# A change to a kernel

A Trainium2 kernel in Tile. Each change is traced through the code before it is run; then its result is given, and at the end why.

## The inputs

From the reference program:

~~~python
D_MODEL = 1024
BATCH = 1
SEQ = 512
DEPTH = 1
CHUNK = 64
LEFT_CHUNKS = 8
BAND = (LEFT_CHUNKS + 1) * CHUNK
N_HEADS = 8
HEAD_DIM = 64
ATTN_W = N_HEADS * HEAD_DIM
CONV_W = D_MODEL // 2
CONV_K = 3
MAX_REL_PAST = 256
NUM_REL = (CHUNK - 1) + MAX_REL_PAST + 1
PLE_DIM = 256
N_GROUPS = 4
EXPERTS_PER_GROUP = 8
N_EXPERTS = N_GROUPS * EXPERTS_PER_GROUP
TOP_K = 2
D_EXPERT = 512
BLK = 128
EPS = 1e-6
IN_WIDTHS = [ATTN_W, ATTN_W, ATTN_W, CONV_W, CONV_W, CONV_W, D_MODEL, D_MODEL]
IN_TOTAL = sum(IN_WIDTHS)
SPLITS = [int(v) for v in np.cumsum(IN_WIDTHS)[:-1]]
DEPTH_2 = 2
N_META = 16
N_A_LAYERS = DEPTH_2 // 2
N_B_LAYERS = DEPTH_2 - N_A_LAYERS
POOL_WINDOWS = (2, 4, 8, 16)
N_POOL_GROUPS = len(POOL_WINDOWS)
POOL_GROUP_DIM = D_MODEL // N_POOL_GROUPS
N_Q_HEADS = D_MODEL // HEAD_DIM
N_KV_HEADS = max(1, N_Q_HEADS // 8)
GROUP = N_Q_HEADS // N_KV_HEADS
ATTN_DIM = N_Q_HEADS * HEAD_DIM
KV_DIM = N_KV_HEADS * HEAD_DIM
WINDOW = 128
BLOCK = 128
N_BUCKETS = 32
def setup_inputs(seed=0):
    out = dict(first_inputs(seed))
    for name, value in second_inputs(seed + 1).items():
        if name != "x":
            out[name + "_2"] = value
    return out
def setup_inputs(seed=0):
    import zlib
    import numpy as np
    out = dict(_drawn_inputs(seed))
    spreads = {}
    factors = {'g_q': 6.283,
     'g_k': 4.637,
     'b_group': 41.143,
     'b_router': 3.684,
     'g_ple': 30.944,
     'b_ple_gate': 32.838,
     'b_k_2': 51.991,
     'b_q_2': 5.808,
     'sinks_2': 8.0}
    for name, (base, spread) in spreads.items():
        noise = np.random.default_rng([zlib.crc32(name.encode()), seed]).standard_normal(out[name].shape)
        drawn = base * np.exp(spread * noise) if base else spread * noise
        out[name] = __import__('jax').numpy.asarray(drawn.astype(out[name].dtype))
    for name, factor in factors.items():
        out[name] = (out[name] * factor).astype(out[name].dtype)
    return out
~~~

## The kernel

This version passes the check below. Parts that the changes do not touch are left out, as marked.

~~~python
import math
from collections import deque
from contextlib import ExitStack
import numpy as np
import concourse.bass as bass
import concourse.tile as tile
from concourse import mybir
from concourse.masks import make_identity
F32 = mybir.dt.float32
F32R = mybir.dt.float32r
F16 = mybir.dt.float16
BF16 = mybir.dt.bfloat16
I32 = mybir.dt.int32
AF = mybir.ActivationFunctionType
OP = mybir.AluOpType
AX = mybir.AxisListType
P = 128
D = 1024
S = 512
NT = S // P
KC = D // P
EPS = 1e-6
NEG = -1e30
N_META = 16
L2 = S + N_META
HALF = L2 // 2
D_FF = 2816
FC = D_FF // P
N_E = 32
U = 2048
SL = 64
WIDE = {"wide": 6, "wide2": 2}
TURN = 2
# ... lines 34 to 39 stand in the diff
def bcast(ap, n):
    return bass.AP(tensor=ap.tensor, offset=ap.offset, ap=[[0, n]] + [list(x) for x in ap.ap])
class Rows:
    def __init__(self, net, ats):
        self.net, self.nc, self.ats = net, net.nc, ats
    def choose(self, j):
        n = len(self.ats)
        if j == 0:
            self.one = self.net.picks.tile([P, NT, 2, SL], F32, tag="one", name="one", bufs=2)[:, :, :n]
        self.nc.vector.tensor_tensor(self.one[:, :, j], self.net.slot[:, None, :].to_broadcast([P, NT, SL]),
                                     self.ats[j][:, :, None].to_broadcast([P, NT, SL]), OP.is_equal)
    def gather(self, k0):
        n = len(self.ats)
        if k0 % 4 == 0:
            self.ps = self.net.tmp()[:, :4 * n * SL].rearrange("p (k a) -> p k a", k=4)
        for k in range(k0, k0 + 2):
            for t in range(NT):
                self.nc.tensor.matmul(self.ps[:, k % 4], self.net.n2[t][:, k * P:(k + 1) * P],
                                      self.one[:, t].rearrange("p j s -> p (j s)"), start=t == 0, stop=t == NT - 1)
    def split(self, k0):
        n = len(self.ats)
        if k0 == 0:
            self.x = self.net.pw.tile([P, 2, KC, 2 * SL], F32R, tag="xT", name="xT", bufs=2)[:, :n]
        x = self.x[:, :, k0:k0 + 4].rearrange("p j k a -> p k j a")
        self.net.split(x[:, :, :, :SL], x[:, :, :, SL:], self.ps.rearrange("p k (j s) -> p k j s", j=n))
class Block:
    def __init__(self, net, pool, rows, j, si, y2):
        self.net, self.nc, self.pool = net, net.nc, pool
        self.rows, self.j, self.si, self.y2 = rows, j, si, y2
        self.ps, self.sb, self.py = [None, None], [None, None], None
    def mm(self, i, k0, w, n=4):
        if k0 == 0:
            self.ps[i] = self.net.acc()
        for r in range(n):
            for k, x in enumerate(w(r)):
                kc = k0 + r
                self.nc.tensor.matmul(self.ps[i], self.rows.x[:, self.j, kc], x, start=kc + k == 0, stop=kc == KC - 1 and k == 1)
    def evac(self, i):
        sb = self.sb[i] = self.pool.tile([P, 4, P], F32, tag="gu", name="gu")
        self.nc.scalar.copy(sb.rearrange("q fc p -> q p fc"), self.ps[i].rearrange("q (p fc) -> q p fc", fc=4))
    def fold(self, i):
        if i == 0:
            self.pt = self.net.tmp()
        for fc in range(4):
            c0 = 256 * i + SL * fc
            self.nc.tensor.matmul(self.pt[:, c0:c0 + SL], self.sb[i][:, fc], self.net.sel, start=True, stop=True)
    def silu(self):
        self.hd = self.pool.tile([P, 256], F32, tag="hd", name="hd")
        self.nc.scalar.activation(self.hd, self.pt[:, 0:256], AF.Silu)
    def mult(self):
        self.nc.vector.tensor_tensor(self.hd, self.pt[:, 256:512], self.hd, OP.mult)
# ... lines 91 to 98 stand in the diff
                for k, x in enumerate(w(fc - f0, slice(512 * hf, 512 * hf + 512))):
                    self.nc.tensor.matmul(self.py[hf], self.hT[:, fc], x, start=fc + k == 0, stop=fc == 3 and k == 1)
    def add(self):
        self.ys = self.pool.tile([SL, D], F32, tag="ys", name="ys")
        for hf in range(2):
            y = self.ys[:, 512 * hf:512 * hf + 512]
            self.nc.scalar.copy(y, self.py[hf][SL:, :])
            self.nc.vector.tensor_tensor(y, self.py[hf][:SL, :], y, OP.add)
    def scatter(self):
        return self.nc.gpsimd.indirect_dma_start(
            out=self.y2, out_offset=bass.IndirectOffsetOnAxis(ap=self.si(), axis=0), in_=self.ys, in_offset=None,
            bounds_check=2 * S - 1, oob_is_err=False)
class Net:
    def __init__(self, ctx, tc, a):
        self.ctx, self.tc, self.nc, self.a = ctx, tc, tc.nc, a
        nc = self.nc
        pool = lambda name, bufs, **k: ctx.enter_context(tc.tile_pool(name=name, bufs=bufs, **k))
        self.const = pool("const", 1)
        self.small = pool("small", 4)
        self.ps = pool("ps", 1, space=bass.MemoryType.PSUM)
        self.dram = pool("scratch", 1, space=bass.MemoryType.DRAM)
        self.wp = pool("wp", 1)
        self.keep = pool("keep", 1, reuse_waits="tile")
        self.front = ExitStack()
        self.wide = self.front.enter_context(tc.tile_pool(name="wide", bufs=1, reuse_waits="tile"))
        self.n_ = 0
        self.wr, self.wn, self.raw_wide, self.cut_wide = 0, 0, (0,), (0,)
        c = self.const
        self.ident = c.tile([P, P], F32, name="ident")
        make_identity(nc, self.ident)
        self.mhalf = c.tile([P, 8], F32, name="mhalf")
        nc.gpsimd.memset(self.mhalf, -0.5)
        self.eps = c.tile([P, 8], F32, name="eps")
        nc.gpsimd.memset(self.eps, EPS)
        self.h = self.rows()
    def rows(self):
        x = []
        for _ in range(2):
            self.n_ += 1
            y = self.keep.tile([P, 2 * D], F32, tag="h", bufs=2, name=f"h{self.n_}")
            x += [y[:, :D], y[:, D:]]
        return x
    def acc(self, name="acc"):
        self.n_ += 1
        return self.ps.tile([P, 512], F32, tag="acc", bufs=6, name=f"{name}{self.n_}")
    def tmp(self, name="tmp"):
        self.n_ += 1
        return self.ps.tile([P, 512], F32, tag="tmp", bufs=2, name=f"{name}{self.n_}")
    def load(self, src, shape):
        ra, rb = shape
        assert ra * rb <= U
        self.n_ += 1
        at = self.raw_wide[self.wr % len(self.raw_wide)]
        if at == 1:
            raw = self.slab8()
        elif at == 2:
            raw = self.keep.tile([P, 4 * L2], F32, tag="y", bufs=2, name=f"raw{self.n_}")
        elif at == 3:
            raw = self.keep.tile([P, 2 * D], F32, tag="h", bufs=2, name=f"raw{self.n_}")
        else:
            raw = self.wp.tile([P, U], F32, tag="raw", bufs=2, name=f"raw{self.n_}")
        raw = raw[:, :ra * rb]
        self.wr += 1
        self.nc.sync.dma_start(raw.rearrange("p (a b) -> p a b", a=ra), src)
        step = min(ra, U // 2 // rb)
        return raw, shape, step, [None] * -(-ra // step)
    def slab8(self, tag="wide"):
        self.n_ += 1
        return self.wide.tile([P, U], F32, tag=tag, bufs=WIDE[tag], name=f"{tag}{self.n_}")
    def pair(self, tag="wide"):
        return [self.slab8(tag).bitcast(F32R).rearrange("p (a b) -> p a b", a=4) for _ in range(2)]
    def conv(self, w, i):
        raw, (ra, rb), step, parts = w
        k = min(step, ra - i * step)
        self.n_ += 1
        if self.cut_wide[self.wn % len(self.cut_wide)]:
            x = self.slab8("wide2").bitcast(F32R)
            t = [x[:, :U // 2], x[:, U // 2:]]
        else:
            t = [self.wp.tile([P, U // 2], F32R, tag=tag, bufs=4, name=f"{tag}{self.n_}") for tag in ("whi", "wlo")]
# ... lines 179 to 188 left out
    def parts(self, w):
        return lambda r, cs=slice(None): [x[:, r % w[2], cs] for x in w[3][r // w[2]]]
# ... lines 191 to 202 left out
    def rstd(self, ss, rows, n, eps=True, out=None):
        r = self.small.tile([P, 8], F32, tag="rstd", bufs=8, name="rstd")[:rows, :n] if out is None else out
# ... lines 205 to 213 left out
    def gain(self, pool, src, rows=P, tag="gain", bufs=2):
# ... lines 215 to 218 left out
    def to_feature(self, x, rows, to, col):
        nc = self.nc
        for q in range(2):
            ps = self.tmp()
# ... lines 223 to 227 left out
    def mixer(self):
        nc, tc, a = self.nc, self.tc, self.a
        nT2 = [self.pair() for _ in range(2)]
        nT = lambda kc, cs=slice(None): [x[:, kc % 4, cs] for x in nT2[kc // 4]]
# ... lines 232 to 234 left out
        with tc.tile_pool(name="mx_e", bufs=2, reuse_waits="tile") as pe:
# ... lines 236 to 238 left out
            gm = [self.acc() for _ in range(2)]
            for t in range(NT):
# ... lines 241 to 249 left out
                for hf in range(2):
                    cs = slice(512 * hf, 512 * hf + 512)
# ... lines 252 to 255 left out
        at = ExitStack()
# ... lines 257 to 275 left out
        def tok_group(c0, halves=None, first=None):
            ps = [self.acc() for _ in range(NT)]
            for u in range(2):
# ... lines 279 to 281 left out
                for j0 in range(0, 4, n):
                    for t in range(NT):
                        for j in range(j0, j0 + n):
                            kc = 4 * u + j
                            self.mm3(ps[t], nT(kc, slice(t * P, (t + 1) * P)), w(j), kc == 0, kc == KC - 1)
# ... lines 287 to 290 left out
        def qk(j, dst, ps):
            x4 = pa.tile([P, NT, S], F32, tag="PT", name="x4", bufs=1)
            out = []
            for t in range(NT):
# ... lines 295 to 303 left out
                def turn(t=t, x=x):
                    pst = self.tmp()
# ... lines 306 to 314 left out
        for t, ps in enumerate(tok_group(1024, ks)):
            nc.vector.tensor_tensor(vt[:, t], ps, bb[:, 2], OP.add)
        rel = a["rel1"]
        for h in range(8):
# ... lines 319 to 323 left out
            for t in range(NT):
                n = P * (t + 1)
                pss = self.tmp()
# ... lines 327 to 336 left out
                pst = self.tmp()
# ... lines 338 to 341 left out
            pso = self.tmp()
# ... lines 343 to 346 left out
        def feat_group(c0):
            w = self.weight(w_in[:, :, c0:c0 + 256], (8, 256))
            out = []
            for m in range(2):
                ps = self.acc()
                for kc in range(KC):
                    self.mm3(ps, w(kc, slice(m * P, (m + 1) * P)), nT(kc),
# ... lines 354 to 384 left out
        for g in range(4):
# ... lines 386 to 391 left out
            for nm, c0, bc in (("a", 3072, 24), ("c", 4096, 32)):
                w = self.weight(w_in[:, :, c0 + 256 * g:c0 + 256 * (g + 1)], (8, 256))
                for m in range(2):
                    ps = self.acc()
                    for kc in range(KC):
                        self.mm3(ps, w(kc, slice(m * P, (m + 1) * P)), nT(kc),
# ... lines 398 to 402 left out
            for nm, wsrc, src in (("a", w_pa, ya), ("c", w_pc, yc)):
                w = self.weight(wsrc[:, :, 256 * g:256 * (g + 1)], (4, 256))
                for m in range(2):
                    ps = self.acc()
                    for kc in range(4):
                        self.mm3(ps, w(kc, slice(m * P, (m + 1) * P)), [x[:, kc] for x in src],
# ... lines 409 to 413 left out
    def head(self):
# ... lines 415 to 418 left out
        ps = [self.acc() for _ in range(NT)]
# ... lines 420 to 441 left out
    def out_tile(self, t, k0, k1):
        if k0 == 0:
            self.po = self.acc()
# ... lines 445 to 453 left out
    def logit_rows(self, t):
        nT = self.nT[:, t % 2]
        for q in range(2):
            ps = self.tmp()
# ... lines 458 to 461 left out
    def logits(self, t):
        nT = self.nT[:, t % 2]
        ps = self.acc()
# ... lines 465 to 468 left out
    def logits_out(self, t):
        ps = self.acc()
# ... lines 471 to 486 left out
    def embed(self):
        for u in range(2):
            ps = self.acc().rearrange("p (k b) -> p k b", k=2)
# ... lines 490 to 495 left out
        for hf in range(2):
            for t in range(NT):
                ps = self.acc()
# ... lines 499 to 502 left out
    def warm(self, n):
        ps = self.acc()
# ... lines 505 to 510 left out
        before = pe.tile([P, P], BF16, name="before", bufs=1)
        nc.vector.tensor_scalar(before, iof, 0.0, None, op0=OP.is_gt)
        ones = pe.tile([P, P], BF16, name="ones", bufs=1)
        nc.vector.memset(ones, 1.0)
        slot = self.slot = pr.tile([P, SL], F32, name="slot", bufs=1)
        nc.gpsimd.iota(slot, pattern=[[1, SL]], base=1, channel_multiplier=0, allow_small_or_imprecise_dtypes=True)
# ... lines 517 to 519 left out
        tokv = self.tokv = pr.tile([P, 2, NT], F32, name="tokv", bufs=1)
        nc.gpsimd.iota(tokv, pattern=[[S, 2], [P, NT]], base=1, channel_multiplier=1,
                       allow_small_or_imprecise_dtypes=True)
        self.ones, self.before, self.rank = ones, before, rank
    def route(self):
        nc, pe, pr, lg, rank = self.nc, self.rt, self.pr, self.lg, self.rank
        ones, before, slot, tokv = self.ones, self.before, self.slot, self.tokv
        V, G = nc.vector, nc.gpsimd
        T = lambda shape, name: pe.tile([P] + shape, F32, name=name, bufs=1)
        bc = lambda x, n: x[:, :, None].to_broadcast([P, NT, n])
        gl, el = lg[:, :, 0:4], lg[:, :, 4:36]
        gm, w1_ = T([NT], "gm"), T([NT, 4], "w1_")
        em, g1, first = T([NT, N_E], "em"), T([NT, 4], "g1"), T([3, NT], "first")
        oh = self.oh = [pr.tile([P, NT, N_E], F32, name=f"oh{k}", bufs=1) for k in range(2)]
        top = [T([NT], "top0"), T([NT], "top1")]
        mem = pe.tile([P, NT, N_E], BF16, name="mem", bufs=1)
        def pick(ts):
            n = ts.stop - ts.start
            bc = lambda x, m: x[:, ts, None].to_broadcast([P, n, m])
            rk = lambda m: rank[:, None, :m].to_broadcast([P, n, m])
            def first_of(x, to, best, at, m):
                V.tensor_reduce(best[:, ts], x, AX.X, OP.max)
                yield
                if n == 1:
                    V.scalar_tensor_tensor(to, x, best[:, ts], rk(m), op0=OP.is_equal, op1=OP.mult)
                else:
                    V.tensor_tensor(to, x, bc(best, m), OP.is_equal)
                    yield
                    V.tensor_tensor(to, to, rk(m), OP.mult)
                yield
                V.tensor_reduce(at[:, ts], to, AX.X, OP.max)
                yield
                V.tensor_tensor(to, rk(m), bc(at, m), OP.is_equal)
                yield
            g, e = g1[:, ts], em[:, ts]
            yield from first_of(gl[:, ts], g, gm, first[:, 2], 4)
            V.tensor_scalar(g, g, -1.0, -NEG, op0=OP.add, op1=OP.mult)
            yield
            V.tensor_tensor(e.rearrange("p t (g e) -> p t g e", g=4), el[:, ts].rearrange("p t (g e) -> p t g e", g=4),
                            g[:, :, :, None].to_broadcast([P, n, 4, 8]), OP.add)
            yield
            for k in range(2):
                o = oh[k][:, ts]
                yield from first_of(e, o, top[k], first[:, k], N_E)
                if k == 0:
                    V.scalar_tensor_tensor(e, o, NEG, e, op0=OP.mult, op1=OP.add)
                    yield
            V.tensor_tensor(mem[:, ts], oh[0][:, ts], oh[1][:, ts], OP.add)
        chains = [pick(slice(0, 2)), pick(slice(2, 3)), pick(slice(3, 4))]
        def turns(n, k):
            for _ in range(n):
                for x in chains[:k]:
                    next(x, None)
        turns(3, 1)
        turns(10, 2)
        yield
        turns(20, 3)
        pps = self.tmp()
        pv = pps.rearrange("p (a b) -> p a b", b=N_E)
        for t in range(NT):
            for u in range(t + 1):
                nc.tensor.matmul(pv[:, t], before if u == t else ones, mem[:, u], start=u == 0, stop=u == t)
        for u in range(NT):
            nc.tensor.matmul(pv[:, NT], ones, mem[:, u], start=u == 0, stop=u == NT - 1)
        at = self.at = pr.tile([P, NT, N_E], F32, name="at", bufs=1)
        V.scalar_tensor_tensor(at, pv[:, 0:NT], 1.0, mem, op0=OP.add, op1=OP.mult)
        cnt = pe.tile([P, N_E], F32, name="cnt", bufs=1)
        V.tensor_copy(cnt, pv[:, NT])
        self.cnt = cnt
        yield
        vv = pe.tile([P, 2, NT, N_E], F16, name="vv", bufs=1)
        pos = []
        for k in range(2):
            t1 = pe.tile([P, NT, N_E], F32, tag="t1", name="t1")
            G.tensor_tensor(t1, at, oh[k], OP.mult)
            pos.append(T([NT], f"pos{k}"))
            V.tensor_reduce(pos[k], t1, AX.X, OP.add)
            G.tensor_tensor(vv[:, k], oh[k], bc(tokv[:, k], N_E), OP.mult)
        sm = [x.rearrange("p t e -> p (t e)").bitcast(F16).rearrange("p (t s) -> p t s", t=NT) for x in (em, t1)]
        for k in range(2):
            for t in range(NT):
                G.tensor_scalar(sm[k][:, t], slot, pos[k][:, t:t + 1], None, op0=OP.is_equal)
        yield
        ips = self.tmp()
        for k in range(2):
            for t in range(NT):
                nc.tensor.matmul(ips[:SL, :N_E], sm[k][:, t], vv[:, k, t], start=k + t == 0,
                                 stop=k == 1 and t == NT - 1)
        self.si = pr.tile([SL, N_E], I32, name="si", bufs=1)
        self.indices(pe, ips[:SL, :N_E], self.si, N_E)
        yield
        V.tensor_tensor(w1_, gl, bc(gm, 4), OP.subtract)
        nc.scalar.activation(w1_, w1_, AF.Exp)
        den = T([NT], "den")
        V.tensor_reduce(den, w1_, AX.X, OP.add)
        e2, w = T([NT], "e2"), self.w
        V.tensor_tensor(e2, top[1], top[0], OP.subtract)
        nc.scalar.activation(e2, e2, AF.Exp)
        dd = T([NT], "dd")
        V.scalar_tensor_tensor(dd, e2, 1.0, den, op0=OP.add, op1=OP.mult)
        V.reciprocal(w[0], dd)
        V.tensor_tensor(w[1], w[0], e2, OP.mult)
        yield
        ex = self.ex = pr.tile([P, N_E], F32, name="ex", bufs=1)
        ex2 = T([N_E], "ex2")
        G.tensor_scalar(ex, cnt, float(SL), None, op0=OP.is_gt)
        for b in range(2 * SL, S, SL):
            G.tensor_scalar(ex2, cnt, float(b), None, op0=OP.is_gt)
            G.tensor_tensor(ex, ex, ex2, OP.add)
        tot = T([1], "tot")
        V.tensor_reduce(tot, ex, AX.X, OP.add)
        self.toti = pr.tile([P, 1], I32, name="toti", bufs=1)
        V.tensor_copy(self.toti, tot)
    def indices(self, pool, v, si, n):
        V = self.nc.vector
        f = pool.tile([SL, N_E], F32, tag="ixf", name="ixf")[:, :n]
        V.tensor_scalar(f, v, 0.0, 4096.0, op0=OP.is_equal, op1=OP.mult)
        V.scalar_tensor_tensor(si, v, -1.0, f, op0=OP.add, op1=OP.add)
    def moe(self):
        nc, tc, a = self.nc, self.tc, self.a
        pr = self.picks = self.pr
        self.w = [self.const.tile([P, NT], F32, name=f"wch{k}") for k in range(2)]
        y2 = self.dram.tile([2 * S, D], F32, name="y2")
        sel = self.sel = pr.tile([P, SL], F32, name="sel")
        src = {"g": a["w1"], "u": a["w3"], "d": a["w2"]}
        raws, ready = deque(), deque()
        todo = deque(range(6 * N_E))
        def load():
            if todo:
                e, i = divmod(todo.popleft(), 6)
                nm, u = "gud"[i // 2], i % 2
                rows, cols = (KC, 512) if nm in "gu" else (4, D)
                v = src[nm][e].rearrange("(p k) n -> p k n", k=rows)
                raws.append(self.load(v[:, u * rows // 2:(u + 1) * rows // 2], (rows // 2, cols)))
        def conv(i=None):
            if i != 1:
                self.conv(raws[0], 0)
            if i != 0:
                w = raws.popleft()
                self.conv(w, 1)
                load()
                ready.append(self.parts(w))
        with tc.manual_schedule():
            self.route_consts()
            nc.vector.tensor_tensor(sel, self.ident[:, :SL], self.ident[:, SL:], OP.add)
            self.wr, self.wn, self.raw_wide, self.cut_wide = 0, 0, RAW_WIDE, CUT_WIDE
            self.out_tile(0, 0, KC)
            for _ in range(8):
                load()
            conv()
            self.out_tile(1, 0, KC)
            self.logit_rows(0)
            self.out_tile(2, 0, KC)
            self.logit_rows(1)
            self.logits(0)
            load()
            conv()
            self.out_tile(3, 0, KC)
            self.logits_out(0)
            self.logit_rows(2)
            self.logits(1)
            self.logits_out(1)
            self.logits(2)
            self.logits_out(2)
            self.logit_rows(3)
            route = self.route()
            next(route)
            self.logits(3)
            self.logits_out(3)
            self.warm(WARM_ROUTE)
            load()
            load()
            load()
            next(route)
            pairs = [Rows(self, [self.at[:, :, e + j] for j in range(2)]) for e in range(0, N_E, 2)]
            for x in pairs[:2]:
                for j in range(2):
                    x.choose(j)
            self.mx.close()
            es = ExitStack()
            pw = self.pw = es.enter_context(tc.tile_pool(name="moew", bufs=1, reuse_waits="tile"))
            conv()
            for k0 in (0, 4):
                pairs[0].gather(k0)
                pairs[0].gather(k0 + 2)
                pairs[0].split(k0)
        blk = [Block(self, pw, pairs[e // 2], e % 2, lambda e=e: self.si[:, e:e + 1], y2) for e in range(N_E)]
        scat = []
        def finish(b):
            b.add()
            st = b.scatter()
            for o in scat:
                tc.declare_no_dep(st.ins, o.ins, reason="each slot has a row of its own")
            scat.append(st)
        def expert(e):
            b = blk[e]
            nxt = pairs[e // 2 + 1] if e + 2 < N_E else None
            k0 = 4 * (e % 2)
            w = ready.popleft
            more = (lambda: next(route, None)) if e == 0 else (lambda: None)
            b.mm(0, 0, w())
            more()
            if e:
                conv()
            if e and e != TURN:
                finish(blk[e - 1])
# ... lines 726 to 731 stand in the diff
            conv()
            more()
            if e == N_E - 1:
                self.embed_load()
                self.h = self.rows()
                for t in range(NT):
                    nc.sync.dma_start(self.h[t], self.hd[t * P:(t + 1) * P])
                self.tail.st.tick(2)
            b.mm(1, 4, w())
# ... lines 741 to 754 stand in the diff
            if nxt:
                nxt.split(k0)
# ... lines 757 to 763 stand in the diff
            more()
        with tc.manual_schedule():
            for e in range(TURN):
                expert(e)
            finish(blk[TURN - 1])
        n_more = nc.values_load(self.toti[0:1, 0:1], min_val=0, max_val=15)
        with tc.If(n_more > 0):
            self.more_blocks(n_more, pw, y2)
        with tc.manual_schedule():
            for e in range(TURN, N_E):
                expert(e)
            self.wproj = [self.embed_weight(hf) for hf in range(2)]
            finish(blk[-1])
            y = [self.keep.tile([P, 4 * L2], F32, tag="y", bufs=2, name=f"proj{i}") for i in range(2)]
            proj = self.proj = [y[t // 2][:, D * (t % 2):D * (t % 2) + D] for t in range(NT)]
            self.embed()
        es.close()
        self.front.close()
        return y2, proj
    def more_blocks(self, n_more, pw, y2):
        nc, tc, a = self.nc, self.tc, self.a
        V = nc.vector
        es = ExitStack()
        pe = es.enter_context(tc.tile_pool(name="more", bufs=1, reuse_waits="tile"))
        T = lambda shape, name: pe.tile([P] + shape, F32, name=name)
        j = T([1], "mj")
        V.memset(j, 0.0)
        io = T([N_E], "mio")
        nc.gpsimd.iota(io, pattern=[[1, N_E]], base=0, channel_multiplier=0, allow_small_or_imprecise_dtypes=True)
        cum = T([N_E], "mcum")
        V.tensor_copy(cum[:, 0:1], self.ex[:, 0:1])
        for e in range(1, N_E):
            V.tensor_tensor(cum[:, e:e + 1], cum[:, e - 1:e], self.ex[:, e:e + 1], OP.add)
        with tc.For_i(0, n_more, 1):
            le, ej, oe, fb = T([N_E], "mle"), T([1], "mej"), T([N_E], "moe_"), T([1], "mfb")
            V.tensor_scalar(le, cum, j, None, op0=OP.is_le)
            V.tensor_reduce(ej, le, AX.X, OP.add)
            V.tensor_scalar(oe, io, ej, None, op0=OP.is_equal)
            V.tensor_tensor(le, cum, self.ex, OP.subtract)
            V.tensor_tensor(le, le, oe, OP.mult)
            V.tensor_reduce(fb, le, AX.X, OP.add)
            V.tensor_tensor(fb, j, fb, OP.subtract)
            V.tensor_scalar(fb, fb, float(SL), float(SL), op0=OP.mult, op1=OP.add)
            V.tensor_scalar(j, j, 1.0, None, op0=OP.add)
            eji = pe.tile([P, 1], I32, name="meji")
            V.tensor_copy(eji, ej)
            on, at, val = self.rt.tile([P, NT, N_E], F32, tag="t1", name="mon"), T([NT], "mat"), T([2, NT], "mval")
            one = oe[:, None, :].to_broadcast([P, NT, N_E])
            V.tensor_tensor(on, self.at, one, OP.mult)
            V.tensor_reduce(at, on, AX.X, OP.add)
            V.tensor_scalar(at, at, fb, None, op0=OP.subtract)
            for k in range(2):
                V.tensor_tensor(on, self.oh[k], one, OP.mult)
                V.tensor_reduce(val[:, k], on, AX.X, OP.add)
            V.tensor_tensor(val, val, self.tokv, OP.mult)
            V.tensor_tensor(val[:, 0], val[:, 0], val[:, 1], OP.add)
            si = pe.tile([SL, 1], I32, name="msi")
            x = Rows(self, [at])
            x.choose(0)
            b = Block(self, pw, x, 0, lambda: si[:, 0:1], y2)
            ips = self.tmp()
            for t in range(NT):
                nc.tensor.matmul(ips[:SL, 0:1], x.one[:, t, 0], val[:, 0, t:t + 1], start=t == 0, stop=t == NT - 1)
            self.indices(pe, ips[:SL, 0:1], si, 1)
            e = nc.values_load(eji[0:1, 0:1], engines=(mybir.EngineType.SP,), min_val=0, max_val=N_E - 1)
            def part(src):
                raw = pe.tile([P, 512], F32, tag="mraw", name="mraw")
                w = [pe.tile([P, 512], F32R, tag=f"mw{i}", name=f"mw{i}") for i in range(2)]
                nc.sync.dma_start(raw, src)
                self.split(w[0], w[1], raw)
                return w
            W = {"g": a["w1"], "u": a["w3"], "d": a["w2"]}
            for k0 in (0, 4):
                x.gather(k0)
                x.gather(k0 + 2)
                x.split(k0)
            for i, nm in enumerate("gu"):
                v = W[nm][bass.ds(e, 1)].rearrange("o (p kc) c -> p (o kc) c", kc=KC)
                for kc in range(KC):
                    w = part(v[:, kc])
# ... lines 844 to 850 left out
            for fc in range(4):
                w = [part(v[:, fc, 512 * hf:512 * hf + 512]) for hf in range(2)]
                b.down(fc, lambda r, cs: w[cs.start // 512], 1)
# ... lines 854 to 862 left out
class Clock:
    LAG, GRAIN = 0.14, 16
    def __init__(self):
        self.at, self.floor, self.cur = {}, 0.0, 0.0
        self.tiles, self.rings = {}, {}
    def reset(self):
        self.at, self.floor, self.cur = {}, 0.0, 0.0
# ... lines 870 to 874 left out
    def add(self, t, bufs=None):
# ... lines 876 to 879 left out
        if bufs is not None:
# ... lines 881 to 884 left out
        self.tiles[t.name] = np.full((2, n // self.GRAIN + 1), free)
# ... lines 886 to 894 left out
        at = np.array([x.offset % row if row > 1 else 0])
# ... lines 896 to 911 left out
    def start(self, eng, ins, outs):
        return self.first(eng, *[[p for p in map(self.part, x) if p is not None] for x in (ins, outs)])
    def op(self, eng, dur, ins, outs, late=0.0, chain=False):
        ins, outs = [[p for p in map(self.part, x) if p is not None] for x in (ins, outs)]
        t = self.first(eng, ins, [] if chain else outs)
        self.at[eng] = end = t + dur
# ... lines 918 to 951 left out
class Engine:
    def __init__(self, real, name, clock):
        self.real, self.name, self.clock, self.ident = real, name, clock, None
    def __getattr__(self, m):
        f = getattr(self.real, m)
        def call(*a, **k):
            if self.ident is not None and k.get("start", True) and a[0].shape[0] == P and a[0].shape[-1] >= P:
# ... lines 959 to 963 left out
    def warm(self, a):
        c, ident = self.clock, self.ident
        wait = c.start("tensor", a[1:], []) - c.start("tensor", [], a[:1])
        if wait > IDLE:
            out = a[0][:, :P]
            for _ in range(int(WARM * wait / 0.107)):
# ... lines 970 to 973 left out
        self.real, self.bufs, self.clock = real, bufs, clock
    def tile(self, *a, bufs=None, **k):
        bufs = bufs or self.bufs
# ... lines 977 to 986 left out
class Stream:
    RING, RAW = 4, 2
    def __init__(self, net, nc, clock):
        self.net, self.nc, self.pool, self.clock = net, nc, net.wp, clock
        self.units, self.order = [], []
        self.raw, self.left, self.live, self.ready = {}, {}, {}, {}
        self.todo = deque()
        self.n_load = self.n_conv = self.n_take = self.n_free = self.low = 0
    def unit(self, src, ra, rb, by="row", fix=None):
        n = -(-ra * rb // (U // 2))
        cut = []
        for i in range(n):
            if by == "row":
                k = -(-ra // n)
                cut.append((slice(i * k, min(ra, (i + 1) * k)), slice(0, rb)))
            else:
                k = rb // n
                cut.append((slice(0, ra), slice(i * k, (i + 1) * k)))
# ... lines 1005 to 1023 left out
    def tick(self, n=1):
        for _ in range(n):
# ... lines 1026 to 1030 left out
    def fill(self):
        c = self.clock
        while self.todo:
            eng, key, _ = self.todo[0]
# ... lines 1035 to 1047 left out
        at = [rs.start] if self.units[u][3] else None
# ... lines 1049 to 1073 left out
    def take(self, n):
        out = []
        for _ in range(n):
# ... lines 1077 to 1081 left out
    def free(self, parts):
        for p in parts:
            assert self.live.pop(self.n_free) is p
            self.n_free += 1
        self.pump()
class Rest:
    def __init__(self, net, out):
        self.net, self.tc, self.a, self.out = net, net.tc, net.a, out
# ... lines 1090 to 1095 left out
        self.rings, self.n_acc, self.held = {}, 0, None
        self.st = Stream(net, self.nc, self.clock)
        self.halves = [slice(0, 256), slice(256, L2)]
# ... lines 1099 to 1125 left out
    def turn(self):
        if self.st.low:
            self.st.fill()
        while self.sides and min(self.sides)[0] <= self.clock.now and (
                self.held is None or self.n_acc - self.held <= 4):
# ... lines 1131 to 1135 left out
    def main(self, *gens):
        for g in gens:
            self.clock.cur = self.clock.now
            for _ in g:
                self.turn()
    def until(self, *what):
        while not all(k in self.done for k in what):
# ... lines 1143 to 1161 left out
    def acc(self):
        place = self.claim("acc", 6)
        self.n_acc += 1
        return self.net.acc(), place.append
    def tmp(self):
        place = self.claim("tmp", 2)
        return self.net.tmp(), place.append
    def main_acc(self):
        if self.held is None:
            self.held = self.n_acc
        ps, place = self.acc()
# ... lines 1173 to 1176 left out
    def tile(self, tag, bufs, shape, dt=F32):
        self.n_ += 1
        return self.pool.tile(shape, dt, tag=tag, bufs=bufs, name=f"{tag}_{self.n_}")
# ... lines 1180 to 1207 left out
    def post_add(self, parts, rows, hs, g, done=None, ends=()):
        V = self.V
        sums = [self.square(x, rows) if s is None else s for _, x, s in parts]
# ... lines 1211 to 1215 left out
        for cs, x, _ in parts:
            V.scalar_tensor_tensor(x, x, r, g[:rows, cs], op0=OP.mult, op1=OP.mult)
            V.tensor_tensor(hs[:rows, cs], x, hs[:rows, cs], OP.add)
            if done is not None:
# ... lines 1220 to 1223 left out
    def pre(self, tile, g):
        hs, rows, col = tile
# ... lines 1226 to 1234 left out
        for q in range(2):
            yield from self.room("tmp", 2)
            v, end = self.tmp()
# ... lines 1238 to 1244 left out
            if g is None:
# ... lines 1246 to 1272 left out
    def combine(self, y2):
# ... lines 1274 to 1279 left out
        for t in range(NT):
# ... lines 1281 to 1283 left out
            for q in range(2):
                cs = slice(512 * q, 512 * q + 512)
# ... lines 1286 to 1292 left out
    def features(self, t):
        h = self.net.h[t]
        s = self.square(h, P)
        for q in range(2):
            yield from self.room("tmp", 2)
            v, end = self.tmp()
# ... lines 1299 to 1305 left out
        self.net.rstd(s, P, 1, out=self.rg[:, t:t + 1])
        self.mark(("n", t))
        yield
    def gate(self, then):
        for hf in range(2):
            self.until(("n", 0))
            w = []
            for ts in ((0,), (1,), (2, 3)) if hf == 0 else ((0,), (1,), (2,), (3,)):
                self.until(*[("n", t) for t in ts])
                self.held = self.n_acc
                banks = [self.acc() for _ in ts]
                for kc in range(KC):
                    if len(w) <= kc // 2:
                        w += self.st.take(1)
                    for t, (ps, _) in zip(ts, banks):
# ... lines 1321 to 1330 left out
    def gate_out(self, t, hf, ps, end):
        cs = slice(512 * hf, 512 * hf + 512)
# ... lines 1333 to 1363 left out
    def bands(self):
        own, other = [self.tile("kt", 2, [P, L2]) for _ in range(2)]
# ... lines 1366 to 1370 left out
    def pool_tile(self, tile, prev, before, gains):
        nc, V = self.nc, self.V
        hs, rows, col = tile
        if rows == P and self.proj is not None:
            yield ("h", col // P, 1)
        yield ("begun",)
        if before is not None:
# ... lines 1378 to 1381 left out
        keep = self.slab()[:rows]
# ... lines 1383 to 1390 left out
        if prev is not None:
# ... lines 1392 to 1394 left out
        for q in range(2):
            yield from self.room("tmp", 2)
            ps, end = self.tmp()
            for j in range(4):
                kc = 4 * q + j
                g = kc // 2
                ks = slice(kc * P, (kc + 1) * P)
# ... lines 1402 to 1413 left out
        for q in range(2):
            yield from self.room("acc", 6)
            ps, end = self.acc()
# ... lines 1417 to 1422 left out
            parts.append((slice(512 * q, 512 * q + 512), ps[:rows], None))
        self.mark(("c", col))
        yield
        yield from self.post_add(parts, rows, hs, gains[0], ends=ends)
        yield from self.pre(tile, gains[1])
        self.mark(("f0", col))
# ... lines 1429 to 1432 left out
    def up(self, f0, f1, cols, act):
        for f in range(f0, f1):
# ... lines 1435 to 1440 left out
            for cs in cols:
# ... lines 1442 to 1444 left out
                for w in (wg, wu):
                    pss.append(self.acc())
                    yield from self.chain(pss[-1][0][:, :n], [([x[:, kc] for x in w], [x[:, kc, cs] for x in self.x])
                                                              for kc in range(KC)])
                if cs is cols[-1]:
# ... lines 1450 to 1472 left out
    def plan_down(self, lay, f0, f1):
        wdn = self.a["w_down"][lay].rearrange("(fc p) n -> p fc n", p=P)
        for dq in range(4):
            self.st.add(self.st.unit(wdn[:, f0:f1, 256 * dq:256 * dq + 256], f1 - f0, 256, "col"))
    def down(self, f0, f1, cols, act, yT, first):
        for c in range(KC):
            w, = self.st.take(1)
            for cs in cols:
                ps = self.main_acc()[:, :cs.stop - cs.start]
                for f in range(f0, f1):
                    self.reach(act, f, cs)
                    self.mm3(ps, [x[:, f - f0] for x in w], [x[:, cs] for x in act[f]], f == f0, f == f1 - 1)
                    yield
                if cs is cols[-1]:
                    self.st.free([w])
                y = yT[c // 4].rearrange("p (a b) -> p a b", a=4)[:, c % 4, cs]
                if first:
                    self.nc.scalar.copy(y, ps)
                else:
                    self.V.tensor_tensor(y, ps, y, OP.add)
                self.held = None
    def plan_down_tokens(self, lay, f0, f1):
        wdn = self.a["w_down"][lay].rearrange("(fc p) n -> p fc n", p=P)
        for hf in range(2):
            for u in range(f0, f1, 4):
                v = min(u + 4, f1)
                self.st.add(self.st.unit(wdn[:, u:v, 512 * hf:512 * hf + 512], v - u, 512))
    def down_tokens(self, f0, f1, act, yt, first, last):
        for hf in range(2):
            cs = slice(512 * hf, 512 * hf + 512)
            nh = (f1 - f0) // 2
            by_tile = last is not None and hf == 1
            ps = {} if by_tile else {t: self.main_acc() for t in range(NT)}
            def step(t, i, w):
                for k in range(2):
                    f = f0 + 2 * i + k
                    ts = slice(t * P, (t + 1) * P)
                    self.reach(act, f, ts)
                    self.mm3(ps[t], [x[:, ts] for x in act[f]], [x[:, k] for x in w],
                             f == f0, f == f1 - 1)
            def end(t):
# ... lines 1514 to 1520 left out
                if last is not None:
# ... lines 1522 to 1540 left out
    def to_window(self, tile, yT, g):
        hs, rows, col = tile
        parts, ends = [], []
        for q in range(2):
            yield from self.room("acc", 6)
            ps, end = self.acc()
# ... lines 1547 to 1550 left out
            parts.append((slice(512 * q, 512 * q + 512), ps[:rows], None))
        yield
        yield from self.post_add(parts, rows, hs, g, ends=ends)
# ... lines 1554 to 1574 left out
    def window_consts(self):
        nc, a = self.nc, self.a
        self.kT = [self.tile("kt", 2, [P, L2]) for _ in range(2)]
# ... lines 1578 to 1594 left out
    def kv(self, cs, tiles):
# ... lines 1596 to 1598 left out
        for nm in range(2):
# ... lines 1600 to 1606 left out
            else:
                for g in range(2):
                    gs = slice(64 * g, 64 * g + 64)
# ... lines 1610 to 1615 left out
        for t, col, rows in tiles:
            ps, end = self.tmp()
# ... lines 1618 to 1624 left out
    def q(self, half):
        cs = slice(256 * half, 256 * half + 256)
# ... lines 1627 to 1639 left out
    def heads(self, t, hq, d):
# ... lines 1641 to 1643 left out
        k0 = n - P
        g = hq // 2
        hs = slice(4 * hq + d, 4 * hq + 4, 2)
# ... lines 1647 to 1654 left out
        yield from self.room("acc", 6)
        ps, end = self.acc()
# ... lines 1657 to 1685 left out
        yield from self.room("tmp", 2)
        ps, end = self.tmp()
# ... lines 1688 to 1700 left out
        yield from self.room("acc", 6)
        ps, end = self.acc()
        vp = self.vt[NT] if t == 0 else self.vt[t - 1]
        gs = slice(64 * g, 64 * g + 64)
# ... lines 1705 to 1717 left out
    def o_proj(self, ts, bo, then):
        ss, mix = {}, None
        for hf in range(2):
            cs = slice(512 * hf, 512 * hf + 512)
            w = self.st.take(4)
            for t in ts:
                self.until(*[("a", t, i, d) for i in range(4) for d in range(2)])
                if mix is None:
# ... lines 1726 to 1740 left out
    def plan(self):
        self.plan_rows(self.a["w_ple_gate"], self.scaled("gp"))
        for lay, plan_down in ((0, self.plan_down), (1, self.plan_down_tokens)):
# ... lines 1744 to 1746 left out
            for f0, f1 in self.groups:
                for f in range(f0, f1, 2):
                    self.plan_up(lay, f)
                plan_down(lay, f0, f1)
# ... lines 1751 to 1757 left out
    def run(self, y2, proj):
        nc, a, net, st = self.nc, self.a, self.net, self.st
# ... lines 1760 to 1763 left out
        for nm, bufs in (("ps", 1), ("small", 4), ("keep", 1), ("wp", 1)):
# ... lines 1765 to 1772 left out
        H, Q, F = self.halves, [slice(0, 256), slice(256, S)], [slice(0, S)]
        self.state, self.proj = {}, proj
        g = []
        def begin():
            yield ("pool",)
            self.means = [self.tile("big", 2, [P, D], F32R) for _ in range(2)]
# ... lines 1779 to 1784 left out
        if y2 is not None:
# ... lines 1786 to 1794 left out
        if y2 is not None:
            self.main(self.gate(then))
        else:
            self.mark(("y", 1))
            for _ in range(2):
# ... lines 1800 to 1803 left out
        self.until(("f0", 0), ("f0", P))
# ... lines 1805 to 1807 left out
        self.until(("f0", 2 * P), ("f0", 3 * P), ("f0", S))
# ... lines 1809 to 1811 left out
        yT = [self.ybuf() for _ in range(2)]
        self.main(self.down(0, 8, H, act, yT, True))
        act = {}
        self.main(self.up(8, 16, H, act), self.down(8, 16, H, act, yT, False))
        act = {}
        self.main(self.up(16, 22, H, act), self.down(16, 22, H[1:], act, yT, False))
# ... lines 1818 to 1820 left out
        self.main(self.down(16, 22, H[:1], act, yT, False))
# ... lines 1822 to 1825 left out
        self.oT = [self.act4() for _ in range(2)]
        self.scores = [x[:, i] for x in [self.big().rearrange("p (a k b) -> p a k b", a=2, k=2) for _ in range(2)]
# ... lines 1828 to 1830 left out
        rows = [(t, P * t, P) for t in range(NT)] + [(NT, S, N_META)]
        self.main(self.kv(H[1], rows[2:]))
        for _ in range(4):
# ... lines 1834 to 1837 left out
        def after(t, m, s0, s1):
            yield from self.post_add([(slice(0, 512), m[:, :512], s0), (slice(512, D), m[:, 512:], s1)], P,
# ... lines 1840 to 1849 left out
        yt = [self.ybuf() for _ in range(2)]
# ... lines 1851 to 1855 left out
        def last(t, y, hf):
            cs = slice(512 * hf, 512 * hf + 512)
            ss[t, hf] = self.square(y[:, cs], P)
            if hf:
                rows = slice(t * P, (t + 1) * P)
                self.side(self.post_add([(slice(0, 512), y[:, :512], ss[t, 0]), (slice(512, D), y[:, 512:], ss[t, 1])],
# ... lines 1862 to 1913 left out
        net = Net(ctx, tc, a)
        net.mixer()
        net.head()
        net.tail = Rest(net, out)
        net.tail.gp = net.const.tile([P, KC], F32, name="gplec")
# ... lines 1919 to 1932 left out
~~~

## The check

Each version is built for the chip and then run in the instruction-level simulator with its race detector on. The run must end, and the outputs must be finite and agree with the reference within bounds. A version can fail by a data race, a semaphore race, a deadlock, NaN or inf, wrong values, a read of memory that it has not written, or a refusal by the build. The simulator fills memory that was never written with NaN and refuses most reads of bytes that still belong to an earlier tile. Tile gives a tile its slot at its first write; tiles of one tag take their slots in the order in which the code first writes them, while other ready work may be reordered; a deadlock over slots is found when the kernel is built.

## Change 1, to the kernel above

~~~diff
--- before.py
+++ after.py
@@ -34,6 +34,7 @@
 AHEAD, LOW, HURRY = 0.5, 2, 3.0
 WARM_ROUTE = 48
 WARM_FIRST = 22
+BUSY = 2
 IDLE, WARM = 0.5, 0.5
 RAW_WIDE = (1, 1, 1, 1, 0, 0, 2, 2, 3, 3, 1, 1)
 CUT_WIDE = (1, 1, 0, 0, 0, 0)
@@ -91,8 +92,12 @@
     def hid_split(self):
         self.hT = self.pool.tile([P, 4, 2 * SL], F32R, tag="hT", name="hT")
         self.net.split(self.hT[:, :, :SL], self.hT[:, :, SL:], self.hd.rearrange("p (a b) -> p a b", a=4))
+    def busy(self, n, w):
+        self.py = [self.net.acc() for _ in range(2)]
+        for i in range(n):
+            self.nc.tensor.matmul(self.py[i % 2], self.rows.x[:, self.j, 0], w(0, slice(0, 512))[0], start=True, stop=True)
     def down(self, f0, w, n=2):
-        if f0 == 0:
+        if self.py is None:
             self.py = [self.net.acc() for _ in range(2)]
         for fc in range(f0, f0 + n):
             for hf in range(2):
@@ -726,6 +731,8 @@
             b.mm(0, 4, w())
             conv()
             b.evac(0)
+            if nxt:
+                nxt.gather(k0)
             b.mm(1, 0, w())
             b.fold(0)
             conv()
@@ -741,14 +748,12 @@
             b.evac(1)
             b.silu()
             if nxt:
-                nxt.gather(k0)
+                nxt.gather(k0 + 2)
             b.fold(1)
             b.mult()
             if e + 1 < N_E:
                 conv(0)
             b.hid_split()
-            if nxt:
-                nxt.gather(k0 + 2)
             more()
             if e + 1 < N_E:
                 conv(1)
@@ -757,7 +762,9 @@
             if k0 and e + 3 < N_E:
                 for j in range(2):
                     pairs[e // 2 + 2].choose(j)
-            b.down(0, w())
+            wd = w()
+            b.busy(BUSY, wd)
+            b.down(0, wd)
             if e + 1 < N_E:
                 conv()
             b.down(2, w())
~~~

### Trace

1. The hunks, in order.
- Hunk 1: adds the constant `BUSY = 2`.
- Hunk 2: adds `Block.busy`, which takes two `acc` tiles (PSUM, bufs=6) into `self.py` and writes each with a matmul. `down` now allocates on `self.py is None` instead of `f0 == 0`.
- Hunk 3: `nxt.gather(k0)` moves up to just after `b.evac(0)`. It allocates `Rows.ps` on tag `tmp` (PSUM, bufs=2).
- Hunk 4: `nxt.gather(k0 + 2)` moves from after `hid_split` to before `b.fold(1)`.
- Hunk 5: `wd = w()`, then `b.busy(BUSY, wd)`, then `b.down(0, wd)`.

2. Operands of `busy`. `self.rows.x[:, self.j, 0]` is [128, 128] F32R, the stationary operand that `mm` uses for kc=0. It was written by `split(0)` before `b.mm(0, 0, ...)`. `wd` comes from `parts`; a down unit has shape (2, 1024), so `step = min(2, 1024 // 1024) = 1`. `w(0, slice(0, 512))[0]` is `w[3][0][0][:, 0, 0:512]`, [128, 512] F32R, filled by `conv` before it enters `ready`. The output is [128, 512] fp32, one bank. Shapes and memories are legal.

3. Do the `busy` products leak into the result? Trip i=0 writes `py[0]`, trip i=1 writes `py[1]`, each with `start=True, stop=True`. In `down(0)`, fc=0, hf=0, k=0 gives `start=fc + k == 0`, true, and the same holds for hf=1. The Trainium skill page "PSUM — Partial Sum Buffer" states that a first matmul clears the written-bits of its bank and overwrites, and that matmuls complete in program order. All 128 partitions and 512 columns are overwritten, so the junk is gone.

4. Allocation in `down`. `__init__` sets `self.py` to None. In `expert`, `busy` sets it, and neither `down(0)` nor `down(2)` allocates again. In `more_blocks`, fc=0 finds None and allocates, fc=1..3 reuse it, as before. The `acc` order per expert stays `ps[0]`, `ps[1]`, `py[0]`, `py[1]`. `ready.popleft` is still called six times per expert. Nothing changes here.

5. Order on tag `tmp`, before the change. `fold(0)` allocates `pt`, then `gather(k0)` allocates `ps`; k0 is 0 or 4, so `k0 % 4 == 0` holds and k0+2 allocates nothing. In expert 0, `more()` adds tiles. The `next(route)` calls before the loop run up to the yield after `self.cnt = cnt`. In expert 0, call 1 builds `vv` and `sm`, call 2 runs `ips = self.tmp()` with its matmuls and `indices`, calls 3 and 4 take no `tmp`. The old order was `pt`, `ips`, `ps`. With two slots, `ps` needed `pt` or `ips` released, and `ips` is released after `indices`, whose reads come earlier in the code. No cycle.

6. Order on `tmp`, after the change, expert 0 (k0=0, nxt=`pairs[1]`).
- `nxt.gather(0)` first writes `ps`, columns 0..255. Its last reader is `nxt.split(0)`, near the end of the expert.
- `b.fold(0)` first writes `pt`, columns 0..255. It stays live through `fold(1)` (columns 256..511) and `mult`.
- The second `more()`, after the two `conv()` calls, writes `ips`, a third `tmp` tile.

Both slots are held at that point, by `ps` and `pt`. The `ips` matmuls can start only once one of them is released.

7. Can `pt` or `ps` be released first? `pt` needs `b.mm(1, 4)`, `evac(1)`, `fold(1)` and `mult`. `ps` needs `gather(2)` and `split(0)`. The matmuls among these come after the `ips` matmuls in the code, on TensorE. On data alone none of them reads `ips` or `si`: `si` is first read by `scatter` in `finish(blk[0])`, during expert 1. The question is whether they may pass the blocked `ips` matmuls.

8. The experts are traced under `with tc.manual_schedule():` around `for e in range(TURN): expert(e)`. The Trainium skill does not say what `manual_schedule` does. The printed code interleaves instructions by hand inside it (`turns`, `more()`, `conv(0)` and `conv(1)`), which suggests that the written order is the issue order. Read that way, TensorE holds `ips` ahead of `fold(1)` and `gather(2)`. The page "TensorE: Matmul & The Clock Gate" states that matmuls stay in program order and only weight loads are pulled ahead. VectorE closes the same loop: `indices` reads `ips` and stands before `mult`, the last reader of `pt`. The cycle is `ips` waits for a slot, the slot waits for `mult` or `split(0)`, and those wait behind `ips`.

9. Remaining experts. At e=1 (k0=4), `more` is empty: `ps` and `pt` are the only two tiles, and expert 0's pair has all its readers earlier in the code. At e=15 the pattern is the same. At e=30 and e=31, `nxt` is None, so only `pt` exists. The `If` block after expert 1 finds no open `tmp` tile, since `split(4)` is done. These trips fit two slots.

10. Inputs of the moved `gather`. `pairs[1].one` is chosen before the loop; later pairs are chosen at odd e, one expert before use (e=1 chooses `pairs[2]`, read at e=2). The bytes are written before the first read.

11. Weighing. `busy`, the `down` condition and the moved reads close. The open fault is three live `tmp` tiles on two slots in expert 0. It would dissolve only if later matmuls were moved ahead of `ips`, which the hand-fixed order speaks against. The forecast is a slot deadlock, found at build.

Verdict before the run: it deadlocks (chance of passing: 17 in 100).

### Result

The version deadlocked.

~~~text
DeadlockException: Deadlock detected!
Tile tmp324_3195 (needed by I-3196, InstMatmult from kernel.py::611) is waiting for a slot of tag 'tmp' of pool 'ps' (bufs=2); all of that tag's slots are held by tmp315_3152, tmp317_3170.
Tile raw329_3253 (needed by I-3254, InstDMACopy from kernel.py::167) is waiting for a slot of tag 'y' of pool 'keep' (bufs=2); all of that tag's slots are held by raw263_2682, raw264_2684.
If the tiles on a line above must be live at the same time, raise bufs= for their tag or give some of them another tag.
  line 1936, in kernel: with tile.TileContext(nc) as tc:
~~~

## Trying a fix

Steps 6 to 8 found this fault: tmp324_3195, needed at line 611, is expert 0's `ips`; tmp315_3152 and tmp317_3170 are the early gather's `ps` and fold's `pt`. Raw329_3253 likely only waits behind stalled conversions. Expert 0 alone must gather after `ips`.

~~~diff
--- before.py
+++ after.py
@@ -732,5 +732,5 @@
             conv()
             b.evac(0)
-            if nxt:
+            if nxt and e:
                 nxt.gather(k0)
             b.mm(1, 0, w())
@@ -749,4 +749,6 @@
             b.silu()
             if nxt:
+                if e == 0:
+                    nxt.gather(k0)
                 nxt.gather(k0 + 2)
             b.fold(1)
~~~

Expert 0 again first writes `pt`, `ips`, `ps`, and `indices` frees `ips` before `ps` needs its slot. Later experts take only `ps` and `pt`, two tiles on two slots. Both gathers still precede `split`. The `acc` order and the order of loads and conversions are those of the passing kernel, so the second waiting line should vanish too. The remaining risk is a fault in `busy` that the deadlock hid. Chance of passing: 90 in 100.

The patched version passed the check.

The run confirms, in the simulator and not on a chip, that two slots suffice once expert 0 gathers after `ips`. The patch cures the fault and gives up the early `nxt.gather(k0)` in expert 0; later experts keep it. "Expert 0 alone must gather after `ips`" is too strong: taking `ips` from `self.acc()`, with `bufs=6`, is another place to mend, not run here.

## Why change 1 failed

A tile keeps its slot until its last use ends, so the `tmp` tiles that are live together in the hand-fixed order may not outnumber `bufs=2`. That rule comes from the pool's slots, and the count from the code. Before the change, the gather tile came after `ips`, and `indices` had freed `ips` by then.

On a chip. The build stops while the instructions are being ordered, so no program exists and nothing reaches a chip.

The trace in hindsight. Step 6 decided it by counting `ps`, `pt` and `ips` against two slots, and steps 7 and 8 closed the cycle.

Step 8 rested on a reading that `manual_schedule` keeps the written order. The deadlock settles that doubt, and the one left in step 11, for this kernel: the work that would have freed a slot was not moved ahead of `ips`. Step 2 assumed the layout that left-out lines of `conv` give the parts of `wd`, and step 4 assumed that left-out lines of `more_blocks` leave `py` unset. The patched version keeps `busy`, the new `down` condition and the early gather after expert 0, so its pass agrees with steps 2 to 4, 9 and 10, in the simulator only.

To carry over. When the first write of a tagged tile moves earlier inside a hand-ordered block, list every tile of that tag live from there to its last use and compare the most that are live together with `bufs`. Include tiles taken on one trip only, such as those a resumed generator takes in the first iteration.
